# A change to a kernel

A Trainium2 kernel in raw Bass. Each change is traced through the code before it is run; then its result is given, and at the end why.

## The inputs

From the reference program:

~~~python
D_MODEL = 1024
BATCH = 1
SEQ = 256
DEPTH = 4
N_MIXERS = 3
HEAD_DIM = 64
RMS_EPS = 1e-6
NSA_HEADS = 16
NSA_GROUPS = 4
NSA_REP = NSA_HEADS // NSA_GROUPS
NSA_KV = NSA_GROUPS * HEAD_DIM
CMP_BLOCK = 32
CMP_STRIDE = 16
CMP_HIDDEN = 256
SLC_BLOCK = 64
SLC_TOPK = 16
WINDOW = 512
WIN_QBLOCK = 128
NSA_Q_CHUNK = 64
NSA_IN = NSA_HEADS * HEAD_DIM + 6 * NSA_KV + 3 * NSA_HEADS
NSA_SPLITS = [NSA_HEADS * HEAD_DIM + i * NSA_KV for i in range(7)]
MOBA_HEADS = 16
MOBA_BLOCK = 256
MOBA_TOPK = 3
MOBA_Q_CHUNK = 32
CONV_WIDTH = 3
D_FF = -(-8 * D_MODEL // (3 * 256)) * 256
DEPTH_2 = 2
GRID_W = 64
CTX_LEN = 256
Q_BLOCK = 128
ROPE_THETA = 10000.0
LN_EPS = 1e-5
D_FF_2 = 4 * D_MODEL
MLA_HEADS = 8
MLA_Q_RANK = 512
MLA_KV_RANK = 256
MLA_NOPE = 128
MLA_ROPE = 64
MLA_V = 128
NA_HEADS = 16
NA_HEAD_DIM = D_MODEL // NA_HEADS
NA_WIN_ROWS = 8
NA_WIN_COLS = 16
GQA_HEAD_DIM = 128
GQA_Q_HEADS = D_MODEL // GQA_HEAD_DIM
GQA_KV_HEADS = GQA_Q_HEADS // 4
def setup_inputs(seed=0):
    out = dict(first_inputs(seed))
    for name, value in second_inputs(seed + 1).items():
        if name != "x":
            out[name + "_2"] = value
    return out
def setup_inputs(seed=0):
    import zlib
    import numpy as np
    out = dict(_drawn_inputs(seed))
    spreads = {}
    factors = {'norm_final': 3.011,
     'nsa_cmp_pos_k': 6.396,
     'mla_q_norm_2': 8.0,
     'mla_kv_norm_2': 8.0,
     'na_b_qkv_2': 8.0,
     'na_rpb_2': 8.0}
    for name, (base, spread) in spreads.items():
        noise = np.random.default_rng([zlib.crc32(name.encode()), seed]).standard_normal(out[name].shape)
        drawn = base * np.exp(spread * noise) if base else spread * noise
        out[name] = __import__('jax').numpy.asarray(drawn.astype(out[name].dtype))
    for name, factor in factors.items():
        out[name] = (out[name] * factor).astype(out[name].dtype)
    return out
~~~

## The kernel

This version passes the check below. Parts that the changes do not touch are left out, as marked.

~~~python
from contextlib import ExitStack
import concourse.bass as bass
from concourse import mybir
from concourse.alu_op_type import AluOpType as ALU
import numpy as np
ACT = mybir.ActivationFunctionType
F32 = mybir.dt.float32
F32R = mybir.dt.float32r
AX_X = mybir.AxisListType.X
P = 128
D = 1024
S = 256
KD = D // P
# ... lines 14 to 16 left out
CMP_BLOCK, CMP_STRIDE, CMP_HIDDEN = 32, 16, 256
N_CMP = (S - CMP_BLOCK) // CMP_STRIDE + 1
CS = 16
D_FF = -(-8 * D // (3 * 256)) * 256
FT = D_FF // P
MLA_H, NOPE, ROPE, MLA_V, Q_RANK, KV_RANK = 8, 128, 64, 128, 512, 256
QR, KR = Q_RANK // P, KV_RANK // P
GRID_W = 64
# ... lines 25 to 29 left out
ADA_CHUNKS = 6
MOD_TILES = 2 * ADA_CHUNKS * KD
MOD_LAST = MOD_TILES - KD
LAT = slice(S, 2 * S)
# ... lines 34 to 54 left out
ADA_GATE = range(2, FT - 3, 2)
ADA_DOWN = (1, 3, 5)
ADA_AT = {"ffn": [*ADA_GATE] + [FT + 2 * k + 1 for k in ADA_DOWN], "moba": (2, 4, 6), "nsa": (0,)}
ADA_EARLY = 4 * len(ADA_AT["ffn"]) + len(ADA_AT["moba"]) + len(ADA_AT["nsa"])
ADA_MLP = [[0, 0, 0, 1, 2, 2, 2, 2] + [1, 1, 1, 1, 2, 2, 2, 2] * 2 + [1, 1, 1] + [0] * 5,
           [0, 0, 0, 0, 1, 1, 1, 1] * 2 + [0] * 16]
def _stream():
    units = [(stage, arg, j) for stage, arg in PROGRAM for j in range(len(WIDTHS[stage]))]
    stream, ada = [("weights", n) for n in range(SLOTS)], 0
    for u in range(U):
        if u + SLOTS < U:
            stream.append(("weights", u + SLOTS))
        if u + 1 < U:
            stage, arg, j = units[u + 1]
            many = int((stage, arg) != ("nsa", 0) and j in ADA_AT.get(stage, ()))
            if stage == "mlp":
                many = ADA_MLP[arg][j]
            for _ in range(many):
                stream.append(("ada", ada))
                ada += 1
    return stream, ada
STREAM, ADA_UNITS = _stream()
STREAM_WIDTHS = [UNIT_WIDTHS[n] if kind == "weights" else D for kind, n in STREAM]
assert ADA_UNITS == MOD_TILES
# ... lines 79 to 93 stand in the diff
    def next(self, name):
        self.n[name] += 1
        return self.n[name] - 1
def halves(width):
    cut = -(-width // (2 * P)) * P
    return slice(0, cut), slice(cut, width)
def program(nc, weights, small, x_t, c_rows, ctx_t, na_bias, na_bv, out_t):
    with ExitStack() as ctx:
        def sem(name):
            return ctx.enter_context(nc.semaphore(name))
        def sb(name, shape, dt=F32):
            return ctx.enter_context(nc.sbuf_tensor(name, shape, dt))
        w_hi = sb("w_hi", [P, SLOTS, UC], F32R)
        w_lo_at = nc.sbuf_base
        w_lo = sb("w_lo", [P, SLOTS, UC], F32R)
        w_raw = nc.alloc_sbuf_tensor_at("w_raw", [P, SLOTS, UC], F32, offset=w_lo_at)
        X = sb("X", [P, KD, 2 * S])
        a_both = sb("a_both", [P, 2, KD, 2 * S], F32R)
        a_hi, a_lo = a_both[:, 0], a_both[:, 1]
        hid_both = sb("hid_both", [P, 2, FT * S], F32R)
        hid_hi, hid_lo = hid_both[:, 0], hid_both[:, 1]
        hid_f32 = [nc.alloc_sbuf_tensor_at(f"hid_f32_{j}", [P, FT * S], F32, offset=nc.sbuf_base - (2 - j) * FT * S * 4)
                   for j in range(2)]
# ... lines 117 to 125 left out
        sm = sb("sm", [P, N_SMALL])
        mod = sb("mod", [P, MOD_TILES, 2])
        gate = sb("gate", [P, 2, 3 * HEADS])
        k_cmp = sb("k_cmp", [P, 2, 2 * CS])
# ... lines 130 to 133 left out
        alpha_g, alpha_b = sb("alpha_g", [P, KD]), sb("alpha_b", [P, KD])
        spare = sb("spare", [P, 1])
        stat = sb("stat", [P, S // P])
        r_row = sb("r_row", [P, S])
        ln_stat = sb("ln_stat", [P, 3, 4])
        low_stat = sb("low_stat", [P, 2, 4])
        cmp_max = sb("cmp_max", [P, 2 * HEADS])
        cmp_sum = sb("cmp_sum", [P, 2 * HEADS])
        q_sb, k_sb = qk[:, 0:KD], qk[:, KD:2 * KD]
        sq_sum = p_ring[:, 0, 0:S]
        ln_sum, ln_sq = p_ring[:, 2, :], p_ring[:, 1, :]
        y_acc = q_sb
        k_hi, k_lo = qk_r[:, 0:KD], qk_r[:, KD:2 * KD]
        ps = ctx.enter_context(nc.psum_tensor("ps", [P, 8, 512], F32))
        BANK = {"A": 0, "D": 2, "E": 4}
        products = ps[:, 5:7, :].rearrange("p a (b n) -> p (a b) n", n=S)
        STAT, T0, O0 = 7, 3, 5
        MLA_S = (0, 1, 2, 7)
        PAIR_S, PAIR_T, PAIR_O = ((0, 1), (6, 7)), (4, 5), (2, 3)
        CMP_BANK = 7
        CMP_SUM = (5, 6)
        MEAN, TOK, SPREAD = 4, 5, 6
        STREAM_BANKS = [(4, 5, 5), (7, 6, 6)]
        def col(name, i=0, n=1):
            return sm[:, SMALL[name].start + i:SMALL[name].start + i + n]
        ident, ones = col("ident", 0, P), col("ones", 0, P)
        small_loaded, x_loaded = sem("small_loaded"), sem("x_loaded")
        landed = [sem(f"landed{i}") for i in range(SLOTS)]
        hi_split, lo_split = sem("hi_split"), sem("lo_split")
        unit_done = sem("unit_done")
        mid_ready = sem("mid_ready")
        taken = {r: sem(f"taken_{r}") for r in "ADE"}
        c_loaded, c_late_loaded, ada_landed = sem("c_loaded"), sem("c_late_loaded"), [sem("ada_landed0"), sem("ada_landed1")]
        ada_sum, c_late_ready = sem("ada_sum"), sem("c_late_ready")
        res_sq, res_acc, sum_done = sem("res_sq"), sem("res_acc"), sem("sum_done")
        std_ready = sem("std_ready")
        ln = {e: sem(f"ln_{e}") for e in ("pair", "shift", "squared", "added", "summed", "mean", "totals", "var", "std",
                                          "recip", "spread")}
        recip_ready, spread_done = sem("recip_ready"), sem("spread_done")
        centered, x_norm = sem("centered"), sem("x_norm")
        normed, norm_hi, operand = sem("normed"), sem("norm_hi"), sem("operand")
        hid_f, hid_h, hid_ready = sem("hid_f"), sem("hid_h"), sem("hid_ready")
        low_copied, gate_scaled, silu_done = sem("low_copied"), sem("gate_scaled"), sem("silu_done")
        dve_step, act_step = sem("dve_step"), sem("act_step")
        att = {n: {e: sem(f"{n}_{e}") for e in ("s_ready", "s_taken", "exp_done", "p_ready", "t_ready",
                                                "t_taken", "pv_done", "o_hi", "o_ready")}
               for n in ("nsa0", "nsa1", "moba0", "mla0", "na0")}
        nsa = [{e: sem(f"{e}{j}") for e in ("shifted", "blocks", "blocks_hi", "blocks_ready", "gelu", "gelu_t", "gelu_ready", "cmp_scores",
                                            "cmp_shifted", "cmp_exp", "cmp_p", "cmp_t", "cmp_t_taken")}
               for j in range(2)]
        conv_hi, conv_ready = sem("conv_hi"), sem("conv_ready")
        ctx_loaded, rope_ready, mods_ready = sem("ctx_loaded"), sem("rope_ready"), sem("mods_ready")
        low = {e: sem(f"low_{e}") for e in ("squared", "totals", "std", "recip", "spread")}
        low_high = {e: sem(f"low_high_{e}") for e in "qk"}
        low_split = {e: sem(f"low_split_{e}") for e in "qk"}
        bias_loaded = [sem(f"bias_loaded{i}") for i in range(4)]
        bv_loaded, stored, x_final = sem("bv_loaded"), sem("stored"), sem("x_final")
# ... lines 191 to 219 left out
        def causal_pair(tile, q_tile, k_tile, v_of, first, last, gate_at=None, cmp=None):
# ... lines 221 to 227 left out
            return dict(tile=tile, first=first, last=last, heads=heads, gate=gate_at,
                        rows=[(slice(0, P), col("causal", P, P)), (slice(P, 3 * P), col("causal", 0, 2 * P))],
# ... lines 230 to 248 left out
        def mla_items():
            items = []
            for p in range(MLA_H // 2):
                for part in range(3):
                    for h in (2 * p, 2 * p + 1):
# ... lines 254 to 260 left out
                        none = col("zero")
# ... lines 262 to 303 left out
        NB = 2 * 16 * GROUPS * CS
        blk_hi, blk_lo = hid_hi[:, 0:NB], hid_lo[:, 0:NB]
        kg_hi = hid_hi[:, NB:NB + 2 * GROUPS * CS]
        kg_lo = hid_lo[:, NB:NB + 2 * GROUPS * CS]
        G0 = NB + 2 * GROUPS * CS
# ... lines 309 to 311 left out
        gel = k_sb[0:GROUPS * CS, 4, 0:2 * CMP_HIDDEN]
        GEL_BANK = 4
        c_act = [X[:, KD // 2 * j:KD // 2 * (j + 1), CTX] for j in range(2)]
# ... lines 315 to 328 left out
        conv_z, conv_out = (v_sb[:, 2 * h:2 * h + 2, :].rearrange("p a (b t) -> p (a b) t", b=4) for h in range(2))
        gate_up_slot = [p_ring[:, j, :].rearrange("p (a t) -> p a t", a=2) for j in range(2)]
        low_slot, down_low = p_ring[:, 2, :].rearrange("p (a t) -> p a t", a=2), p_ring[:, 0, S:2 * S]
        down_slot = [p_ring[:, 1, S * h:S * h + S] for h in range(2)]
        norm_slot = [p_ring[:, 2, S * h:S * h + S] for h in range(2)]
        turn_slot = [p_ring[:, 0, S * h:S * h + S] for h in range(2)]
        def mods(layer, chunk, k, s):
            j = (layer * ADA_CHUNKS + chunk) * KD + k
            return mod[:, j, s:s + 1]
        block = ctx.enter_context(nc.Block())
        @block.sync
        def _(sp):
            def load(at):
                kind, n = STREAM[at]
                width = STREAM_WIDTHS[at]
                src = weights[:, at * UC:at * UC + width]
                if kind == "ada":
                    wait(sp, ada_sum, 4 + 2 * (n - 1))
                    if n == ADA_EARLY:
                        sp.wait_ge(att["mla0"]["o_ready"], MLA_H)
                    if n == MOD_LAST:
                        sp.wait_ge(att["na0"]["s_taken"], len(ITEMS["na0"]))
                    sp.dma_start(ada_w[:, n % 2, 0:width], src).then_inc(ada_landed[n % 2], 16)
# ... lines 352 to 359 stand in the diff
                tiles = slice(2 * h, 2 * h + 2)
                sp.wait_ge(x_final, tiles.stop)
                sp.dma_start(out[:, tiles, :], X[:, tiles, LAT]).then_inc(stored, 16)
            sp.wait_ge(stored, 64)
        @block.tensor
        def _(pe):
            cnt = Counts()
            n = dict(tile=0, hid=0, ln=0, chain=0, squares=0, res=0, recip=0, unit=None, fresh=None)
            def mm(out, stationary, moving, start, stop):
                return nc.tensor.matmul(out, stationary, moving, start=start, stop=stop)
            def begin(u):
                wait(pe, lo_split, 2 * u + 1)
                n["unit"] = u
            def weights_at(c):
                u = n["unit"]
                if u is not None and c.stop > halves(UNIT_WIDTHS[u])[0].stop:
                    wait(pe, lo_split, 2 * u + 2)
                    n["unit"] = None
            def wide_tile(out, high, low, xh, both, start, stop):
                if not stop:
                    mm(out, high, both, start, False)
                last = mm(out[:, S:2 * S], low, xh, False, False)
                if stop:
# ... lines 383 to 444 left out
            def residual_sums():
                n["res"] += KD
                pe.wait_ge(res_acc, n["res"])
                for j in range(S // P):
                    last = mm(ps[:, STAT, j:j + 1], sq_sum[:, j * P:(j + 1) * P], ones[:, 0:1], True, True)
                last.then_inc(sum_done, 1)
            def residual_spread():
                n["recip"] += 1
                pe.wait_ge(recip_ready, n["recip"])
                for j in range(S // P):
                    last = mm(ps[:, STAT, j * P:(j + 1) * P], stat[:, j:j + 1].to_broadcast([P, P]), ident, True, True)
# ... lines 456 to 479 left out
            def shift_mean(T):
                pe.wait_ge(ln["pair"], n["ln"] + 1)
                mm(ps[:, STAT, 0:T], ones, ln_sum[:, 0:T], True, True).then_inc(ln["shift"], 1)
            def layer_mean(c, bank):
                n["chain"] += 1
                pe.wait_ge(ln["summed"], n["chain"])
                mm(ps[:, bank, 0:c.stop - c.start], ones, ln_sum[:, c], True, True).then_inc(ln["mean"], 1)
            def layer_totals(c, tok_bank, many):
                n["squares"] += many
                tokens = range((c.stop - c.start) // P)
                for j in tokens:
                    at = c.start + j * P
                    mm(ps[:, tok_bank, j:j + 1], ln_sum[:, at:at + P], ones[:, 0:1], True, True)
                pe.wait_ge(ln["added"], n["squares"])
                for j in tokens:
                    at = c.start + j * P
                    last = mm(ps[:, tok_bank, 4 + j:5 + j], ln_sq[:, at:at + P], ones[:, 0:1], True, True)
                last.then_inc(ln["totals"], 1)
            def layer_spread(first, many, bank, at):
                pe.wait_ge(ln["recip"], n["chain"])
                for j in range(many):
                    last = mm(ps[:, bank, at + j * P:at + (j + 1) * P], ln_stat[:, 2, first + j:first + j + 1].to_broadcast([P, P]),
                              ident, True, True)
# ... lines 503 to 533 left out
            def attention(name):
                a, items = att[name], ITEMS[name]
                for i in range(len(items) + 3):
# ... lines 537 to 550 left out
                    if 0 <= i - 2 < len(items):
# ... lines 552 to 555 left out
                        for to, frm in items[b]["turns"]:
                            last = nc.tensor.transpose(ps[:, T0 + b % 2, to:to + P], p_slot[b % 4][:, frm:frm + P], ident)
# ... lines 558 to 569 left out
            def pair_attention(name, src, beside):
# ... lines 571 to 573 left out
                def out_part(tiles):
# ... lines 575 to 579 left out
                    for k in tiles:
# ... lines 581 to 586 left out
                for i in range(N + 3):
# ... lines 588 to 599 left out
                    if 0 <= b < N:
                        pe.wait_ge(a["p_ready"], b + 1)
                        for e in range(2):
                            if b >= 1:
                                pe.wait_ge(a["t_taken"], 2 * b - 1 + e)
                            for to, frm in items[b]["turns"]:
                                last = nc.tensor.transpose(ps[:, PAIR_T[e], to:to + P], p_pair(name, b)[:, e * W + frm:e * W + frm + P],
                                                           ident)
# ... lines 608 to 626 left out
            WIDE = 4 * GROUPS * CS
            def wide(x, i):
                return x[:, i * GROUPS * CS:(i + 1) * GROUPS * CS].unsqueeze(1).to_broadcast([P, 4, GROUPS * CS])
            def raw_tokens(tt):
                return [(a_hi[:, k, tt * P:tt * P + P], a_lo[:, k, tt * P:tt * P + P]) for k in range(KD)]
            def run_nsa(j):
# ... lines 633 to 640 left out
                N = GROUPS * CS
# ... lines 642 to 662 left out
                for kv in range(2):
                    for m in range(2):
                        c = kv * CMP_HIDDEN + m * P
                        last = nc.tensor.transpose(ps[:, GEL_BANK, (2 * kv + m) * N:(2 * kv + m + 1) * N], gel[:, c:c + P],
                                                   ident[0:N, 0:N])
# ... lines 668 to 687 left out
                for b in range(2):
                    for t in range(2 * REP):
                        c = (b * 2 * REP + t) * 2 * CS
                        last = mm(ps[:, CMP_BANK, c:c + 2 * CS], q_sb[:, t, b * P:(b + 1) * P], k_cmp[:, t // REP, :], True, True)
# ... lines 692 to 699 left out
                def beside(i):
# ... lines 701 to 703 left out
                    if i == 1:
                        pe.wait_ge(nsa[j]["cmp_p"], 1)
                        for g in range(GROUPS):
                            for b in range(2):
                                at = 2 * g + b
                                last = nc.tensor.transpose(ps[:, PAIR_T[at // 4], at % 4 * P:at % 4 * P + P],
                                                           p_cmp[:, (b * HEADS + g * REP) * 32:(b * HEADS + g * REP) * 32 + P], ident)
# ... lines 711 to 808 left out
            def low_sums(i):
                pe.wait_ge(taken["DE"[i]], cnt.n["DE"[i]])
                for j in range(4):
                    last = mm(ps[:, LOW_TOK, 4 * i + j:4 * i + j + 1], low_sq[i][:, j * P:(j + 1) * P], ones[:, 0:1], True, True)
                last.then_inc(low["totals"], 1)
            def low_spread(i):
                pe.wait_ge(low["recip"], i + 1)
                for j in range(4):
                    last = mm(ps[:, LOW_SPREAD, j * P:(j + 1) * P], low_stat[:, i, j:j + 1].to_broadcast([P, P]), ident, True, True)
# ... lines 818 to 890 left out
            pe.wait_ge(small_loaded, 16)
# ... lines 892 to 895 left out
        def _(act):
# ... lines 897 to 901 left out
            def split(u):
                wait(act, landed[u % SLOTS], 16 * (u // SLOTS + 1))
                for c in halves(UNIT_WIDTHS[u]):
                    nc.scalar.copy(w_hi[:, u % SLOTS, c], raw(u, c)).then_inc(hi_split, 1)
# ... lines 906 to 910 left out
            def ahead(u):
                if u + 2 < U:
                    split(u + 2)
# ... lines 914 to 927 left out
            def raw_tile(k, gain):
                r = cnt.next("res")
                if gain is not None:
                    n["tile"] += 1
                    nc.scalar.activation(a_hi[:, k, CTX], X[:, k, LAT], ACT.Copy, scale=gain[:, k:k + 1]).then_inc(norm_hi, 1)
                wait(act, res_acc, r - 1)
                nc.scalar.activation(t_ring[:, r % 2, 0:S], X[:, k, LAT], ACT.Square).then_inc(res_sq, 1)
            def residual_tile(made, k, gain, ring="D"):
                wait(act, taken[ring], made[1] + 1)
                raw_tile(k, gain)
            def ready_sqrt():
                act.wait_ge(act_step, n["step"])
                step(nc.scalar.activation(spare[:, :], col("ones", 0, 1), ACT.Sqrt))
            def residual_deviation():
                n["sum"] += 1
                act.wait_ge(sum_done, n["sum"])
                nc.scalar.activation(stat[:, 0:S // P], ps[:, STAT, 0:S // P], ACT.Sqrt, bias=col("rms_eps"), scale=1.0 / D
                                     ).then_inc(std_ready, 1)
            def mixer_ends(gain, first="D"):
                for i in range(4):
# ... lines 948 to 951 left out
                    for m in range(2):
                        residual_tile(made[m], 2 * i + m, gain, ring)
                    ahead(u)
                residual_deviation()
            def layer_units(cols, T, layer, then=None, first="D"):
# ... lines 957 to 961 left out
                for i in range(4):
# ... lines 963 to 967 left out
                    for k in [[], [0, 1, 2, 3], [4, 5], [6, 7]][i]:
# ... lines 969 to 973 left out
                        nc.scalar.activation(t_ring[:, k % 2, 0:T], X[:, k, cols], ACT.Square).then_inc(ln["squared"], 1)
                act.wait_ge(ln["var"], n["chain"])
                nc.scalar.activation(ln_stat[:, 1, 0:T // P], ln_stat[:, 0, 0:T // P], ACT.Sqrt, bias=col("ln_eps")
# ... lines 977 to 980 left out
                if not then:
                    for k in range(KD):
                        act.wait_ge(x_norm, x0 + k + 1)
                        nc.scalar.activation(X[:, k, cols], X[:, k, cols], ACT.Identity, bias=col("ln2_b", layer * KD + k),
                                             scale=col("ln2_g", layer * KD + k)).then_inc(x_final, 1)
                    return
                for k in range(KD):
# ... lines 988 to 990 left out
                    nc.scalar.activation(t, X[:, k, cols], ACT.Identity, bias=mod_b[:, k, 0:1], scale=mod_g[:, k, 0:1]).then_inc(normed, 1)
                    high_tile(a_hi[:, k, cols], t)
            def stream_layer():
# ... lines 994 to 997 left out
                def square(i, k, c):
                    wait(act, ln["added"], r0 + i - 1)
                    nc.scalar.activation(t_ring[:, i % 2, c], X[:, k, c], ACT.Square).then_inc(ln["squared"], 1)
# ... lines 1001 to 1003 left out
                def deviation(s_):
                    n["chain"] += 1
                    act.wait_ge(ln["var"], n["chain"])
                    nc.scalar.activation(ln_stat[:, 1, 2 * s_:2 * s_ + 2], ln_stat[:, 0, 2 * s_:2 * s_ + 2], ACT.Sqrt, bias=col("ln_eps")
                                         ).then_inc(ln["std"], 1)
                def modulated(k, c, side):
# ... lines 1010 to 1013 left out
                    nc.scalar.activation(t, X[:, k, c], ACT.Identity, bias=mod_b[:, k, side:side + 1], scale=mod_g[:, k, side:side + 1]
# ... lines 1015 to 1027 left out
                split(units[1] + 1)
# ... lines 1029 to 1031 left out
                split(units[1] + 2)
                for i, q in enumerate(made[4:8]):
                    part_square(8 + i, q)
                    if i == 1:
                        split(units[1] + 3)
# ... lines 1037 to 1072 left out
                                                            accum_out=sums[:, i % 4, x:x + 1])
                        last.then_inc(a["exp_done"], 1)
                        if load_bias and i + 2 < N:
                            load_bias(i + 2)
                    if beside:
                        beside(i)
                    b = i - 1
                    if 0 <= b < N:
                        for e in range(2):
                            act.wait_ge(a["t_ready"], 2 * b + e + 1)
                            if b >= PAIR_SLOTS:
                                act.wait_ge(a["pv_done"], b - PAIR_SLOTS + 1)
                            nc.scalar.copy(t_pair(name, b)[:, e * W:(e + 1) * W], ps[:, PAIR_T[e], 0:W]).then_inc(a["t_taken"], 1)
                    b = i - 3
                    if 0 <= b and items[b]["last"]:
                        act.wait_ge(a["pv_done"], b + 1)
                        t = items[b]["tile"]
                        nc.scalar.copy(a_hi[:, t, LAT], ps[:, PAIR_O[t % 2], 0:S]).then_inc(a["o_hi"], 1)
            def skip(rings, times=1):
                for _ in range(times):
                    u, _ = next_unit(rings)
                    ahead(u)
            def run_nsa(j):
                s = nsa[j]
# ... lines 1097 to 1108 stand in the diff
                        act.dma_start(c_act[h], c_rows[:, h].rearrange("p (a b) -> p a b", b=S)).then_inc(c_loaded, 16)
                skip("AA", 2)
                act.wait_ge(taken["A"], cnt.n["A"])
                q_spare = q_sb[:, :, S:2 * S].rearrange("p (a e) t -> p a e t", e=2)
                for e in range(2):
                    for to in range(2):
                        act.dma_start(q_spare[half(to), :, e, :],
                                      k_sb[half(e), 4:6, :].rearrange("p a (b t) -> p (a b) t", b=2)).then_inc(s["shifted"], 16)
                skip("AA", 4)
                def blocks_high(kv):
                    c = slice(kv * NB // 2, (kv + 1) * NB // 2)
                    act.wait_ge(s["blocks"], 4 * kv + 4)
                    nc.scalar.copy(blk_hi[:, c], blk_f[:, c]).then_inc(s["blocks_hi"], 1)
                def gelu(kv, u):
                    act.wait_ge(unit_done, u + 1)
                    nc.scalar.activation(gel[:, kv * CMP_HIDDEN:(kv + 1) * CMP_HIDDEN], ps[0:GROUPS * CS, CMP_SUM[kv], 0:CMP_HIDDEN],
                                         ACT.Gelu_apprx_tanh).then_inc(s["gelu"], 1)
                blocks_high(0)
                skip("AA")
                skip("")
                blocks_high(1)
                skip("AA")
                skip("")
                gelu(0, cnt.n["unit"] - 1)
# ... lines 1133 to 1144 left out
                for e in range(2):
                    for pair in range(2):
                        g = 2 * pair + e
                        ins = nc.scalar.copy(k_cmp[half(e), pair, e * CS:(e + 1) * CS], ps[half(e), bank, g * CS:(g + 1) * CS])
# ... lines 1149 to 1172 left out
                mixer_ends(col("norm_ffn", 3 * j * KD, KD), "A")
            def run_moba(_):
# ... lines 1175 to 1177 left out
                mixer_ends(col("norm_ffn", KD, KD), "A")
            def run_conv(_):
# ... lines 1180 to 1186 left out
                mixer_ends(col("norm_ffn", 2 * KD, KD))
            def run_ffn(i):
                h0 = cnt.n["hid"]
                gain = col("norm_mix", (i + 1) * KD, KD) if i < 3 else None
# ... lines 1191 to 1209 left out
                def down(k):
# ... lines 1211 to 1217 left out
                    residual_tile(made, k, gain)
# ... lines 1219 to 1235 left out
            def run_enter(_):
                split(cnt.n["unit"] + 2)
                for k in range(KD):
# ... lines 1239 to 1241 left out
                    nc.scalar.activation(norm_slot[k % 2], X[:, k, LAT], ACT.Identity, bias=mods(0, 0, k, 0), scale=mods(0, 1, k, 0)
                                         ).then_inc(normed, 1)
                    high_tile(a_hi[:, k, LAT], norm_slot[k % 2])
            def run_mla(_):
# ... lines 1246 to 1248 left out
                def low_tiles(made, ring, dst, gain):
                    for m in range(2):
# ... lines 1251 to 1253 left out
                        nc.scalar.activation(dst[:, m, :], ps[:, bank, :], ACT.Copy, scale=gain[:, m:m + 1]).then_inc(norm_hi, 1)
# ... lines 1255 to 1260 left out
                def low_deviation(i):
                    act.wait_ge(low["totals"], i + 1)
                    nc.scalar.activation(low_stat[:, i, :], ps[:, LOW_TOK, 4 * i:4 * i + 4], ACT.Sqrt, bias=col("rms_eps"),
# ... lines 1264 to 1329 left out
            def run_na(_):
                scaled = sm[:, SMALL["na_bq"]]
                step(nc.scalar.mul(scaled, scaled, HD ** -0.5))
                act.wait_ge(operand, n["tile"])
                act.dma_start(p_ring[:, 0:2, :].rearrange("p a b -> p (a b)"), na_bv).then_inc(bv_loaded, 16)
                act.wait_ge(act_step, n["step"])
                for i in range(4):
                    ring = "DAEA"[i]
                    u, made = next_unit(2 * ring)
                    for m in range(2):
                        drain(k_sb[:, 2 * i + m, :], made[m], func=ACT.Identity, ring=ring, bias=col("na_bk", 2 * i + m))
                    if i > 0:
                        ahead(u)
                for i in range(4):
                    u, made = next_unit("AA")
                    for m in range(2):
                        drain(q_sb[:, 2 * i + m, LAT], made[m], func=ACT.Identity, scale=HD ** -0.5, bias=col("na_bq", 2 * i + m))
                    ahead(u)
                def load_bias(i):
                    for e in range(2):
                        slot = 2 * (i % 2) + e
                        act.dma_start(bias_ring[:, slot, S:2 * S], na_bias[i // 2 * 2 + e, i % 2]).then_inc(bias_loaded[slot], 16)
                for i in range(2):
                    load_bias(i)
# ... lines 1354 to 1360 stand in the diff
                run[stage_name](arg)
        @block.vector
        def _(dve):
            cnt = Counts()
            n = dict(std=0, spread=0, tile=0, ln=0, chain=0, squares=0, step=0, norm=0, low=0, low_part=0)
            v = nc.vector
            def step(ins):
                ins.then_inc(dve_step, 1)
                n["step"] += 1
            def sync():
                dve.wait_ge(dve_step, n["step"])
            def minus(out, a, b):
                return v.tensor_tensor(out, a, b.bitcast(F32), ALU.subtract)
            def split(u):
                for j, c in enumerate(halves(UNIT_WIDTHS[u])):
                    wait(dve, hi_split, 2 * u + j + 1)
                    minus(w_lo[:, u % SLOTS, c], raw(u, c), w_hi[:, u % SLOTS, c]).then_inc(lo_split, 1)
            def ahead(u):
                if u + 2 < U:
                    split(u + 2)
            def next_unit(rings):
                return unit(cnt, rings)
            def skip(rings, times=1):
                for _ in range(times):
# ... lines 1385 to 1410 left out
            def raw_low(k, gain):
                if gain is None:
                    return
                n["tile"] += 1
                dve.wait_ge(norm_hi, n["tile"])
                v.scalar_tensor_tensor(a_lo[:, k, CTX], X[:, k, LAT], gain[:, k:k + 1], a_hi[:, k, CTX].bitcast(F32),
                                       ALU.mult, ALU.subtract).then_inc(operand, 1)
# ... lines 1418 to 1425 left out
            def finish_mods(j0, j1):
                step(v.tensor_tensor(mod[:, j0:j1, :], mod[:, j0:j1, :], col("ada_b", j0, j1 - j0).unsqueeze(2).to_broadcast([P, j1 - j0, 2]),
# ... lines 1428 to 1445 left out
            def scale_residual(k, cols):
                step(v.tensor_scalar(X[:, k, cols], X[:, k, cols], alpha_g[:, k:k + 1], alpha_b[:, k:k + 1], ALU.mult, ALU.add))
# ... lines 1448 to 1457 left out
            def layer_begins(res, cols, T, r0, first="D"):
                total = ln_sum[:, 0:T]
                def residual(k, m, ring="D"):
                    bank = ready(m)
                    for c, s_ in HALVES if cols == ALL else [(LAT, 0)]:
                        src = ps[:, bank, c] if cols == ALL else ps[:, bank, 0:S]
                        last = v.scalar_tensor_tensor(X[:, k, c], src, mods(*res, k, s_), X[:, k, c], ALU.mult, ALU.add)
                    last.then_inc(taken[ring], 1)
                def shifted(k):
                    return v.scalar_tensor_tensor(X[:, k, cols], ps[:, STAT, 0:T], -1.0 / (2 * P), X[:, k, cols], ALU.mult, ALU.add)
# ... lines 1468 to 1471 left out
                v.tensor_tensor(total, X[:, 0, cols], X[:, 1, cols], ALU.add).then_inc(ln["pair"], 1)
# ... lines 1473 to 1485 left out
                step(v.tensor_tensor(total, X[:, 2, cols], X[:, 3, cols], ALU.add))
# ... lines 1487 to 1504 left out
            def layer_units(res, cols, T, then=None, first="D"):
# ... lines 1506 to 1511 left out
                for i in range(2, 4):
# ... lines 1513 to 1517 left out
                    for m in range(2):
# ... lines 1519 to 1521 left out
                        ins = v.tensor_tensor(total, total, X[:, k + m, cols], ALU.add)
# ... lines 1523 to 1530 left out
                def center(k):
                    return v.scalar_tensor_tensor(X[:, k, cols], ps[:, MEAN, 0:T], -1.0 / D, X[:, k, cols], ALU.mult, ALU.add)
# ... lines 1533 to 1541 left out
                for k in range(KD + 1):
                    if k < KD:
# ... lines 1544 to 1547 left out
                        v.tensor_tensor(X[:, k, cols], X[:, k, cols], ps[:, SPREAD, 0:T], ALU.mult).then_inc(x_norm, 1)
# ... lines 1549 to 1562 left out
            def stream_layer(res):
# ... lines 1564 to 1573 left out
                def arrives(q):
                    wait(dve, *q["ready"])
                    x = X[:, q["k"], q["c"]]
                    v.scalar_tensor_tensor(x, ps[:, q["bank"], 0:S], mods(*res, q["k"], int(q["c"] == CTX)), x, ALU.mult, ALU.add
                                           ).then_inc(taken[q["ring"]], 1)
                def counted(i, q):
# ... lines 1580 to 1582 left out
                    ins = v.tensor_tensor(total, total, X[:, q["k"], q["c"]], ALU.add)
# ... lines 1584 to 1588 left out
                def center(k, s_):
                    x = X[:, k, (CTX, LAT)[s_]]
                    step(v.scalar_tensor_tensor(x, ps[:, STREAM_BANKS[s_][0], 0:S], -1.0 / D, x, ALU.mult, ALU.add))
                def normalized(k, s_):
                    x = X[:, k, (CTX, LAT)[s_]]
# ... lines 1594 to 1644 left out
            def add_square():
                r = cnt.next("res")
                wait(dve, res_sq, r + 1)
                wait(dve, res_acc, r)
                v.tensor_tensor(sq_sum, sq_sum, t_ring[:, r % 2, 0:S], ALU.add).then_inc(res_acc, 1)
            def mixer_ends(gain, first="D"):
                step(v.memset(sq_sum, 0.0))
                sync()
                for i in range(4):
                    ring = first if i == 0 else "D"
                    u, made = next_unit(2 * ring)
                    for m in range(2):
                        bank = ready(made[m])
                        k = 2 * i + m
                        v.tensor_tensor(X[:, k, LAT], ps[:, bank, 0:S], X[:, k, LAT], ALU.add).then_inc(taken[ring], 1)
                    for m in range(2):
                        raw_low(2 * i + m, gain)
                        add_square()
                    ahead(u)
            def pair_attention(name, beside=None, bias=False):
                a, items = att[name], ITEMS[name]
                N, W = len(items), WIDTH[name]
                tiles = 0
                for i in range(N + 4):
# ... lines 1669 to 1704 left out
                    if 0 <= b and items[b]["last"]:
                        tiles += 1
                        dve.wait_ge(a["o_hi"], tiles)
                        t = items[b]["tile"]
                        minus(a_lo[:, t, LAT], ps[:, PAIR_O[t % 2], 0:S], a_hi[:, t, LAT]).then_inc(a["o_ready"], 1)
            def attention(name):
                a, items = att[name], ITEMS[name]
                tiles = 0
                for i in range(len(items) + 4):
# ... lines 1714 to 1727 left out
                        for r, (c, _) in enumerate(items[b]["rows"]):
                            last = v.tensor_scalar(p_slot[b % 4][:, c], p_slot[b % 4][:, c], recip[:, b % 4, r:r + 1], None, ALU.mult)
                        last.then_inc(a["p_ready"], 1)
                    b = i - 4
                    if 0 <= b and items[b]["last"]:
                        tiles += 1
                        dve.wait_ge(a["o_hi"], tiles)
                        t = items[b]["tile"]
                        minus(a_lo[:, t, :], ps[:, O0 + t % 2, :], a_hi[:, t, :]).then_inc(a["o_ready"], 1)
            def values(rings, unit_col, width, add=None):
                u, made = next_unit(rings)
                for tt, m in enumerate(made):
                    bank = ready(m)
                    dst = v_sb[:, tt, unit_col:unit_col + width]
                    if add is None:
                        ins = v.tensor_scalar(dst, ps[:, bank, 0:width], stat[:, tt:tt + 1], None, ALU.mult)
                    else:
                        ins = v.tensor_tensor(dst, ps[:, bank, 0:width], add, ALU.add)
                    ins.then_inc(taken["D"], 1)
                ahead(u)
            def run_nsa(j):
                s = nsa[j]
                if cnt.n["unit"] == 0:
# ... lines 1751 to 1764 stand in the diff
                    if j == 1 and n_unit in ADA_AT["nsa"]:
                        ada_tile()
                for kv in range(2):
                    ahead(scaled_unit(lambda pair: k_sb[:, 4 + kv, pair * S:(pair + 1) * S]))
                    besides(kv)
                v_rep = [h.rearrange("p (m g r c) -> p m g r c", m=2, g=GROUPS, r=REP) for h in (vg_hi, vg_lo)]
                step(v.memset(vg_hi.bitcast(F32), 0.0))
                step(v.memset(vg_lo.bitcast(F32), 0.0))
                step(v.memset(p_cmp, 0.0))
                blocks = blk_f.rearrange("p (kv l g c) -> p kv l g c", kv=2, l=16, g=GROUPS)
                step(v.memset(blk_f.rearrange("p (n c) -> p n c", c=CS)[:, :, N_CMP:CS], 0.0))
                def add_positions(kv, par, late):
                    src = q_sb[half(par), kv * GROUPS:(kv + 1) * GROUPS, S:2 * S].rearrange("p g (c o) -> p g c o", o=CMP_STRIDE)
                    pos = sm[half(par), SMALL["pos"].start + (j * 2 + kv) * 16:SMALL["pos"].start + (j * 2 + kv) * 16 + 16]
                    for g in range(GROUPS):
                        at = src[:, g, late:late + N_CMP, par:CMP_STRIDE:2].rearrange("p c l -> p l c")
                        ps_ = pos[:, late * 8:late * 8 + 8].unsqueeze(2).to_broadcast([HD, 8, N_CMP])
                        ins = v.tensor_tensor(blocks[half(par), kv, late * 8:late * 8 + 8, g, 0:N_CMP], at, ps_, ALU.add)
                    ins.then_inc(s["blocks"], 1)
                parts8 = [(kv, par, late) for kv in range(2) for par in range(2) for late in range(2)]
                def query(i):
                    ahead(scaled_unit(lambda m: q_sb[:, 2 * i + m, 0:S]))
                    besides(2 + i)
# ... lines 1788 to 1821 left out
                N = GROUPS * CS
# ... lines 1823 to 1825 left out
                rep = [ps[:, GEL_BANK, (2 + m) * N:(3 + m) * N].rearrange("p (g c) -> p g c", g=GROUPS).unsqueeze(2)
                       .to_broadcast([P, GROUPS, REP, CS]) for m in range(2)]
                for m in range(2):
                    step(v.tensor_copy(v_rep[0][:, m, :, :, 0:CS], rep[m]))
                sync()
                minus(kg_lo, k_gel, kg_hi).then_inc(s["gelu_ready"], 1)
                for m in range(2):
                    ins = minus(v_rep[1][:, m, :, :, 0:CS], rep[m], v_rep[0][:, m, :, :, 0:CS])
# ... lines 1834 to 1842 left out
                rows3 = cmp_s.rearrange("p (n c) -> p n c", c=CS)
                for b in range(2):
                    mask = sm[:, SMALL["cmp_mask"].start + b * CS:SMALL["cmp_mask"].start + (b + 1) * CS]
                    mask = mask.unsqueeze(1).unsqueeze(1).to_broadcast([P, 2, REP, CS])
# ... lines 1847 to 1854 left out
                v.tensor_tensor(rows3, rows3, cmp_max[:, :].unsqueeze(2).to_broadcast([P, 2 * HEADS, CS]), ALU.subtract
                                ).then_inc(s["cmp_shifted"], 1)
                u, _ = next_unit("DD")
                def beside(i):
# ... lines 1859 to 1867 left out
                    for b in range(2):
                        c = slice(b * HEADS, (b + 1) * HEADS)
                        step(v.scalar_tensor_tensor(cmp_sum[:, c], cmp_sum[:, c], col("valid", b), gate[:, b, 0:HEADS],
                                                    ALU.mult, ALU.mult))
                    sync()
                    v.tensor_tensor(p_cmp.rearrange("p (n c) -> p n c", c=32)[:, :, 0:CS], rows3,
                                    cmp_sum[:, :].unsqueeze(2).to_broadcast([P, 2 * HEADS, CS]), ALU.mult).then_inc(s["cmp_p"], 1)
                pair_attention(f"nsa{j}", beside)
                mixer_ends(col("norm_ffn", 3 * j * KD, KD), "A")
            def run_moba(_):
# ... lines 1878 to 1885 left out
                mixer_ends(col("norm_ffn", KD, KD), "A")
            def run_conv(_):
# ... lines 1888 to 1891 left out
                def product(k):
# ... lines 1893 to 1900 left out
                    w = [col("conv_w", j * KD + k) for j in range(3)]
# ... lines 1902 to 1927 left out
                mixer_ends(col("norm_ffn", 2 * KD, KD))
            def run_ffn(i):
# ... lines 1930 to 1935 left out
                gain = col("norm_mix", (i + 1) * KD, KD) if i < 3 else None
# ... lines 1937 to 1962 left out
                def down(k):
# ... lines 1964 to 1967 left out
                    x, total = X[:, k, LAT], down_slot[k % 2]
# ... lines 1969 to 1976 left out
                    raw_low(k, gain)
                    add_square()
# ... lines 1979 to 1988 left out
            def run_enter(_):
                norm_row()
                split(cnt.n["unit"] + 2)
                for k in range(KD + 1):
                    if k < KD:
                        v.scalar_tensor_tensor(X[:, k, LAT], X[:, k, LAT], col("norm_final", k), r_row[:, :], ALU.mult, ALU.mult
# ... lines 1995 to 2005 left out
                for k in range(KD):
                    step(v.tensor_scalar(X[:, k, LAT], X[:, k, LAT], ALPHA, None, ALU.mult))
                    step(v.tensor_scalar(X[:, k, CTX], ctx_raw[:, k, :], ALPHA, None, ALU.mult))
# ... lines 2009 to 2017 left out
            def run_mla(_):
                def low_tiles(i, made, ring, hi, lo, gain):
                    for m in range(2):
# ... lines 2021 to 2025 left out
                        v.scalar_tensor_tensor(lo[:, m, :], ps[:, bank, :], gain[:, m:m + 1], hi[:, m, :].bitcast(F32),
# ... lines 2027 to 2111 left out
            def run_mlp(i):
# ... lines 2113 to 2157 left out
                if i == 1:
                    dve.wait_ge(ada_sum, 2 * MOD_TILES + 4)
                    finish_mods(MOD_LAST, MOD_TILES)
                    sync()
                for q in range(4):
                    up(q)
                    for k in (2 * q, 2 * q + 1):
                        for c, s_ in HALVES if i == 0 else [(LAT, 0)]:
                            y = y_acc[:, k, c] if i == 0 else y_acc[:, k, 0:S]
                            step(v.scalar_tensor_tensor(X[:, k, c], y, mods(i, 5, k, s_), X[:, k, c], ALU.mult, ALU.add))
# ... lines 2168 to 2196 left out
            dve.wait_ge(small_loaded, 16)
# ... lines 2198 to 2272 left out
def _ada_units(i):
    return np.concatenate([np.asarray(i["ada_w_2"][layer]).T for layer in range(2)]).reshape(MOD_TILES, P, D)
# ... lines 2275 to 2277 left out
def _small(i):
    s = np.zeros((P, N_SMALL), np.float32)
    def put(name, a):
        s[:, SMALL[name]] = a
    for name, key in [("norm_mix", "norm_mix"), ("norm_ffn", "norm_ffn"), ("norm_final", "norm_final"), ("ada_b", "ada_b_2"),
                      ("ln1_g", "ln1_g_2"), ("ln1_b", "ln1_b_2"), ("ln2_g", "ln2_g_2"), ("ln2_b", "ln2_b_2"),
                      ("q_norm", "mla_q_norm_2"), ("kv_norm", "mla_kv_norm_2"), ("conv_w", "conv_w")]:
        put(name, _features(i[key]))
    b = np.asarray(i["na_b_qkv_2"][0])
    put("na_bq", _features(b[0:D]))
    put("na_bk", _features(b[D:2 * D]))
    pos = np.stack([i["nsa_cmp_pos_k"], i["nsa_cmp_pos_v"]], axis=1)
    put("pos", pos.reshape(2, 2, CMP_BLOCK // 2, 2 * HD).transpose(3, 0, 1, 2).reshape(P, -1))
    put("rms_eps", RMS_EPS)
    put("ln_eps", LN_EPS)
    q = np.arange(P)[:, None] + P * np.arange(2)[None, :]
    put("valid", q >= CMP_BLOCK - 1)
    c = np.arange(CS)
    seen = (c * CMP_STRIDE + CMP_BLOCK - 1 <= q[:, :, None]) & (c < N_CMP)
    put("cmp_mask", np.where(seen, 0.0, NEG).reshape(P, -1))
    p = np.arange(P)
    put("causal", np.concatenate([np.zeros((P, P)), np.where(p[None, :] <= p[:, None], 0.0, NEG)], axis=1))
    put("ident", np.eye(P))
    put("ones", 1.0)
    d = p % ROPE
    t = np.arange(S)
    pos = np.where((d < ROPE // 2)[:, None], t // GRID_W, t % GRID_W).astype(np.float32)
    n = ROPE // 4
    freqs = np.power(np.float32(ROPE_THETA), -(np.arange(n, dtype=np.float32) / np.float32(n))).astype(np.float32)
    ang = pos * freqs[d % n][:, None]
# ... lines 2308 to 2320 left out
def kernel(**inputs):
# ... lines 2322 to 2325 left out
    weights = np.zeros((P, len(STREAM), UC), np.float32)
    for at, (kind, _) in enumerate(STREAM):
# ... lines 2328 to 2330 left out
    arrays = {
        "weights": weights.reshape(P, len(STREAM) * UC),
        "small": _small(i),
        "x_t": np.ascontiguousarray(i["x"][0].T),
# ... lines 2335 to 2345 left out
~~~

## The check

Each version is built for the chip and then run in the instruction-level simulator with its race detector on. The run must end, and the outputs must be finite and agree with the reference within bounds. A version can fail by a data race, a semaphore race, a deadlock, NaN or inf, wrong values, a read of memory that it has not written, or a refusal by the build. The simulator fills memory that was never written with NaN and refuses most reads of bytes that still belong to an earlier tile. The race detector takes semaphore waits and drains, with what follows from them, as order. Queue order serves between TensorE's matmuls and transposes, except in the row-tile case below; on another engine it does not order a compute instruction's write after an earlier compute instruction's read, whatever the distance. It also counts as data races, when nothing orders them, two engines on one PSUM bank and 32-partition quadrant, reads included; two matmuls from different row tiles of one tiling mode into one bank and quadrant; and two Pool instructions in which different Q7 cores both read or both write the same 16 partitions, the cores being counted from each operand's start partition. A wait on an engine's compute instruction covers its earlier compute instructions. Most reads of SBUF or PSUM bytes last written under another tensor's name are refused, padding included.

## Change 1, to the kernel above

~~~diff
--- before.py
+++ after.py
@@ -79,15 +79,17 @@
 SMALL = {}
 _at = 0
 for _name, _width in [
-    ("norm_mix", 4 * KD), ("norm_ffn", 4 * KD), ("norm_final", KD), ("ada_b", MOD_TILES),
+    ("norm_mix", 4 * KD), ("rms_eps", 1), ("ident", P), ("ones", P), ("norm_ffn", 4 * KD), ("norm_final", KD), ("ada_b", MOD_TILES),
     ("ln1_g", 2 * KD), ("ln1_b", 2 * KD), ("ln2_g", 2 * KD), ("ln2_b", 2 * KD), ("q_norm", QR), ("kv_norm", KR),
-    ("na_bq", KD), ("na_bk", KD), ("conv_w", 3 * KD), ("pos", 2 * 2 * CMP_BLOCK // 2), ("rms_eps", 1), ("ln_eps", 1),
-    ("zero", 1), ("valid", 2), ("cmp_mask", 2 * CS), ("causal", 2 * P), ("ident", P), ("ones", P),
+    ("na_bq", KD), ("na_bk", KD), ("conv_w", 3 * KD), ("pos", 2 * 2 * CMP_BLOCK // 2), ("ln_eps", 1),
+    ("zero", 1), ("valid", 2), ("cmp_mask", 2 * CS), ("causal", 2 * P),
     ("cos", S), ("sin", S),
 ]:
     SMALL[_name] = slice(_at, _at + _width)
     _at += _width
 N_SMALL = _at
+FIRST_SMALL = slice(0, SMALL["ones"].stop)
+REST_SMALL = slice(SMALL["ones"].stop, N_SMALL)
 class Counts:
     def __init__(self):
         self.n = {"unit": 0, "ada": 0, "A": 0, "D": 0, "E": 0, "mid": 0, "hid": 0, "relu": 0, "res": 0}
@@ -352,8 +354,12 @@
                 else:
                     wait(sp, unit_done, n - SLOTS + 1)
                     sp.dma_start(raw(n, slice(0, width)), src).then_inc(landed[n % SLOTS], 16)
-            sp.dma_start(X[:, :, LAT], x_t.rearrange("(k p) t -> p k t", p=P)).then_inc(x_loaded, 16)
-            for at in range(len(STREAM)):
+            load(0)
+            x_rows = x_t.rearrange("(k p) t -> p k t", p=P)
+            for h in range(2):
+                tiles = slice(KD // 2 * h, KD // 2 * (h + 1))
+                sp.dma_start(X[:, tiles, LAT], x_rows[:, tiles]).then_inc(x_loaded, 16)
+            for at in range(1, len(STREAM)):
                 load(at)
             out = out_t.rearrange("(k p) t -> p k t", p=P)
             for h in range(4):
@@ -1097,12 +1103,13 @@
                 if cnt.n["unit"] == 0:
                     gain = col("norm_mix", 0, KD)
                     ready_sqrt()
-                    act.wait_ge(x_loaded, 16)
-                    for k in range(KD // 2):
+                    split(0)
+                    act.dma_start(sm[:, REST_SMALL], small[:, REST_SMALL]).then_inc(small_loaded, 16)
+                    for k in range(KD):
+                        if k % (KD // 2) == 0:
+                            act.wait_ge(x_loaded, 16 * (2 * k // KD + 1))
                         raw_tile(k, gain)
-                    split(0)
-                    for k in range(KD // 2, KD):
-                        raw_tile(k, gain)
+                    act.wait_ge(small_loaded, 32)
                     split(1)
                     residual_deviation()
                     for h in range(2):
@@ -1354,7 +1361,7 @@
                 skip("DDDD", 4)
                 pair_attention("na0", load_bias=load_bias)
                 layer_units(LAT, S, 1, True, "A")
-            act.dma_start(sm[:, :], small).then_inc(small_loaded, 16)
+            act.dma_start(sm[:, FIRST_SMALL], small[:, FIRST_SMALL]).then_inc(small_loaded, 16)
             act.wait_ge(small_loaded, 16)
             run = dict(nsa=run_nsa, ffn=run_ffn, moba=run_moba, conv=run_conv, enter=run_enter, mla=run_mla, mlp=run_mlp, na=run_na)
             for stage_name, arg in PROGRAM:
@@ -1751,14 +1758,13 @@
                     gain = col("norm_mix", 0, KD)
                     step(v.memset(sq_sum, 0.0))
                     sync()
-                    dve.wait_ge(x_loaded, 16)
-                    for k in range(KD // 2):
+                    split(0)
+                    for k in range(KD):
+                        if k % (KD // 2) == 0:
+                            dve.wait_ge(x_loaded, 16 * (2 * k // KD + 1))
                         raw_low(k, gain)
                         add_square()
-                    split(0)
-                    for k in range(KD // 2, KD):
-                        raw_low(k, gain)
-                        add_square()
+                    dve.wait_ge(small_loaded, 32)
                     split(1)
                 norm_row()
                 def besides(n_unit):
~~~

### Trace

1. The hunks, in order.
 - `SMALL`: `rms_eps`, `ident` and `ones` move behind `norm_mix`. New `FIRST_SMALL` and `REST_SMALL` split the columns at the end of `ones`.
 - SP: `load(0)` moves in front of the X load. The X load becomes two DMAs of four k tiles each, both incrementing `x_loaded`; the loop starts at 1.
 - ACT `run_nsa`: `split(0)` moves first, a second `small` DMA is issued, the waits on `x_loaded` become 16 and 32, and a wait `small_loaded` 32 is added.
 - ACT start: the first `small` DMA covers `FIRST_SMALL` only.
 - DVE `run_nsa`: `split(0)` first, `x_loaded` waits 16 and 32, `small_loaded` 32 before `split(1)`.

2. Columns of `sm`. KD = 8, so `norm_mix` is 0..31, `rms_eps` 32, `ident` 33..160, `ones` 161..288. `FIRST_SMALL` is 0..288 and `REST_SMALL` is 289..N_SMALL-1. They are disjoint and together cover the old range. `_small` fills the array by name through `SMALL[name]`, so the host array follows the move. Each name still occurs once. `N_SMALL` is unchanged and no space grows.

3. Who reads `sm` before the second part lands? ACT waits `small_loaded` 16, then `ready_sqrt` reads `ones` and `raw_tile` reads `norm_mix`; both are in the first part. DVE `raw_low` reads `norm_mix` columns 0..7. `add_square` reads `t_ring` and `sq_sum`. PE's printed early readers use `ones[:, 0:1]` and `ident`, again first part. ACT passes `small_loaded` 32 before `residual_deviation`, whose `rms_eps` is in the first part anyway. DVE passes 32 before `norm_row()`. The later use of `cmp_mask`, `pos` and `causal` on DVE is behind its own wait. PE's printed operands from `sm` stay in `ident` and `ones`. No printed read precedes its bytes.

4. Semaphore `small_loaded`: can its 16 be met by the second DMA? ACT issues `act.dma_start(sm[:, FIRST_SMALL], ...)`, then `act.wait_ge(small_loaded, 16)`, and only later `act.dma_start(sm[:, REST_SMALL], ...)`. When the second is issued, the count is already 16 from the first alone. PE and DVE waiting at 16 therefore always rest on the first DMA, and 32 needs both. This pair is serialized by the wait on the issuing engine.

5. `load(0)`: `STREAM[0]` is `("weights", 0)`, going into slot 0. Its source is `at * UC`, unchanged. The remaining loop covers 1..len-1, so nothing is loaded twice or skipped. `landed[0]` reaches 16 from this one DMA; the next unit into slot 0 waits for `unit_done`. The call itself is the same with the same argument.

6. The order of `split(0)`. ACT waits `landed[0]` 16 and does two copies with `hi_split` 1 and 2. DVE waits `hi_split` 1 and 2, subtracts into `w_lo` and raises `lo_split` to 1 and 2. Neither needs X or `res_acc`, so moving it ahead cannot close a cycle: SP issues the weights load first, without any engine. Then ACT k = 0: `norm_hi` 1, `res_acc` wait -1, `res_sq` 1. DVE answers with `operand` 1 and `res_acc` 1. For k = 4 ACT waits `res_acc` 3, which DVE's fourth trip supplies before its own wait at k = 4. For k = 7 ACT waits 6, also supplied. DVE's wait on 32 of `small_loaded` depends on a DMA that ACT issued before its k loop. No deadlock appears.

7. X halves. `tiles` is 0..3 for h = 0 and 4..7 for h = 1. `x_rows[:, tiles]` is [128, 4, 256], and `X[:, tiles, LAT]` has the same shape. DMA into SBUF from DRAM with partitions in dim 0 is a legal pattern.

8. `x_loaded`: what supplies the 16? SP executes, with nothing between the trips, `sp.dma_start(X[:, tiles, LAT], x_rows[:, tiles]).then_inc(x_loaded, 16)` for h = 0 and h = 1. Both are in flight together. ACT at k = 0 runs `act.wait_ge(x_loaded, 16 * (2 * k // KD + 1))`, which is 16 * (0 + 1) = 16; at k = 4 it is 16 * (8 // 8 + 1) = 32. DVE does the same.

9. Does same-queue issue order protect the 16? The Trainium skill's page on DMA says a DMA's completion is up to 16 separate +1 writes, one per SDMA engine, that completion is not FIFO per issuing engine, and that with two DMAs sharing one semaphore the lower threshold can pass on the later DMA's early increments. With 128 partitions each half uses 16 engines. If engine 0 finishes both halves while engine 15 has finished neither, the count can read 16 as, for example, 15 from h = 0 and 1 from h = 1, with a share of tiles 0..3 not yet landed.

10. Is there another order that closes it? ACT's `split(0)` waits `landed[0]`, which belongs to a DMA issued before the X halves and says nothing about them. DVE's `raw_low` and `add_square` wait on ACT's `norm_hi` and `res_sq`, so DVE is no better ordered than ACT. The first read, `X[:, 0, LAT]` in `raw_tile(0)`, rests on the wait at 16 alone. The wait at 32 at k = 4 is sound, because only both full increments make 32, but it comes after reads of tiles 0..3.

11. Contrast with the other multi-DMA semaphores: `stored` has four DMAs and one wait at the total, 64. `landed`, `ada_landed` and `bias_loaded` have one semaphore per slot. Only `x_loaded` now has an intermediate threshold with two unserialized increments.

12. Weighing. The column move, `small_loaded` and the moved split all close. What stays is the wait at 16 on `x_loaded`, which increments of either X half can meet. The same gap leaves the reads of X tiles 0..3 without a firm order after their DMA, so a data race is the sibling report. The defect lies in the semaphore threshold itself and exists on every schedule, so the forecast is a semaphore race; the residual doubt is whether the detector treats one queue's DMAs as ordered.

Verdict before the run: it fails with a semaphore race (chance of passing: 13 in 100).

### Result

The version failed with a semaphore race.

~~~text
SemaphoreRace: Activation (I-16887) waits for semaphore $101 x_loaded >= 16, which can be met by SP (I-59) (incremented it to 16) and also by SP (I-60) (incremented it to 32): on hardware the wait may pass after either.
~~~

## Why change 1 failed

Another version passed the same check. Against the failing version:

~~~diff
--- before.py
+++ after.py
@@ -159,7 +159,7 @@
         def col(name, i=0, n=1):
             return sm[:, SMALL[name].start + i:SMALL[name].start + i + n]
         ident, ones = col("ident", 0, P), col("ones", 0, P)
-        small_loaded, x_loaded = sem("small_loaded"), sem("x_loaded")
+        small_loaded, rest_loaded, x_loaded = sem("small_loaded"), sem("rest_loaded"), [sem("x_loaded0"), sem("x_loaded1")]
         landed = [sem(f"landed{i}") for i in range(SLOTS)]
         hi_split, lo_split = sem("hi_split"), sem("lo_split")
         unit_done = sem("unit_done")
@@ -358,7 +358,7 @@
             x_rows = x_t.rearrange("(k p) t -> p k t", p=P)
             for h in range(2):
                 tiles = slice(KD // 2 * h, KD // 2 * (h + 1))
-                sp.dma_start(X[:, tiles, LAT], x_rows[:, tiles]).then_inc(x_loaded, 16)
+                sp.dma_start(X[:, tiles, LAT], x_rows[:, tiles]).then_inc(x_loaded[h], 16)
             for at in range(1, len(STREAM)):
                 load(at)
             out = out_t.rearrange("(k p) t -> p k t", p=P)
@@ -1104,12 +1104,12 @@
                     gain = col("norm_mix", 0, KD)
                     ready_sqrt()
                     split(0)
-                    act.dma_start(sm[:, REST_SMALL], small[:, REST_SMALL]).then_inc(small_loaded, 16)
+                    act.dma_start(sm[:, REST_SMALL], small[:, REST_SMALL]).then_inc(rest_loaded, 16)
                     for k in range(KD):
                         if k % (KD // 2) == 0:
-                            act.wait_ge(x_loaded, 16 * (2 * k // KD + 1))
+                            act.wait_ge(x_loaded[2 * k // KD], 16)
                         raw_tile(k, gain)
-                    act.wait_ge(small_loaded, 32)
+                    act.wait_ge(rest_loaded, 16)
                     split(1)
                     residual_deviation()
                     for h in range(2):
@@ -1761,10 +1761,10 @@
                     split(0)
                     for k in range(KD):
                         if k % (KD // 2) == 0:
-                            dve.wait_ge(x_loaded, 16 * (2 * k // KD + 1))
+                            dve.wait_ge(x_loaded[2 * k // KD], 16)
                         raw_low(k, gain)
                         add_square()
-                    dve.wait_ge(small_loaded, 32)
+                    dve.wait_ge(rest_loaded, 16)
                     split(1)
                 norm_row()
                 def besides(n_unit):
~~~

Change 1 splits the X load in two: for `h` = 0 and 1, SP runs `sp.dma_start(X[:, tiles, LAT], x_rows[:, tiles]).then_inc(x_loaded, 16)`, with no wait between. ACT then waits `act.wait_ge(x_loaded, 16 * (2 * k // KD + 1))`, which is 16 at k = 0 and 32 at k = 4. The message pairs that first wait with both SP increments, I-59 (to 16) and I-60 (to 32): either may satisfy it.

The rule, from the Trainium skill's DMA page: a DMA's 16 are separate +1 writes by engines that finish independently, and two DMAs in flight on one semaphore can pass the first threshold before the first has landed. For example, 15 from the first half and 1 from the second make 16. `raw_tile(0)` to `raw_tile(3)` may then read tiles 0 to 3 early. The message states the same ambiguity.

In the kernel before the change, one DMA fed `x_loaded` and the wait was for its full 16.

The repair gives each half its own semaphore, `x_loaded[h]`, waited at 16 by ACT and DVE: a cure. The move to `rest_loaded` is not named by the message; the old `small_loaded` pair was serialized by ACT's own wait at 16, so it was likely not needed (not run). A chip could be harmed: the page reports stale reads observed on trn2 in one test program.

The trace in hindsight. The forecast was right. Steps 8 to 10 decided it, with the right cause. Step 6 is false in one place: "which DVE's fourth trip supplies". ACT's wait for `res_acc` 3 at k = 4 is met by DVE's third trip (k = 2); the fourth makes 4. The step's no-deadlock finding is unaffected. Step 11's "Only `x_loaded`" rests on left-out lines: `c_loaded` and `shifted` also take several DMAs, and their waits are not printed. The doubt whether one queue's DMAs count as ordered is settled: their increments do not here. The data race named as sibling, reads of tiles 0 to 3 before landing, is absent from the passing version, where each half has its own wait.

To carry over. When one DMA is split into several on one semaphore, check every wait below the total: unless each later DMA is ordered after the first one's completion or after that wait, the first threshold does not prove that the first has landed.
